# A change to a kernel

A Trainium2 kernel in Tile. Each change is traced through the code before it is run; then its result is given, and at the end why.

## The inputs

From the reference program:

~~~python
D_MODEL = 1024
BATCH = 1
SEQ = 256
DEPTH = 2
N_MIXERS = 2
N_CONV_LAYERS = (DEPTH + N_MIXERS - 1) // N_MIXERS
N_ATTN_LAYERS = DEPTH // N_MIXERS
CONV_WIDTH = 3
N_HEADS = 16
N_KV_HEADS = 4
HEAD_DIM = D_MODEL // N_HEADS
GROUP = N_HEADS // N_KV_HEADS
WINDOW = 128
BLOCK = 128
NEG_INF = -1e30
N_BUCKETS = 32
MAX_DISTANCE = 128
PEER_HEADS = 8
N_KEYS = 128
N_EXPERTS = N_KEYS * N_KEYS
PEER_TOPK = 16
QUERY_DIM = 256
SUB_DIM = QUERY_DIM // 2
PEER_CHUNK = 128
RMS_EPS = 1e-6
kernel_name = "hybrid_conv_swa_peer_encoder"
_drawn_inputs = setup_inputs
def setup_inputs(seed: int = 0) -> dict:
    key = jax.random.key(seed)
    ks = jax.random.split(key, 20)
    D = D_MODEL
    nrm = lambda k, shape, scale: jax.random.normal(k, shape, jnp.float32) * scale
    qkv_cols = (N_HEADS + 2 * N_KV_HEADS) * HEAD_DIM
    return {
        "x": nrm(ks[0], (BATCH, SEQ, D), 1.0),
        "conv_norm_g": 1.0 + nrm(ks[1], (N_CONV_LAYERS, D), 0.02),
        "conv_w_in": nrm(ks[2], (N_CONV_LAYERS, D, 3 * D), D ** -0.5),
        "conv_w": nrm(ks[3], (N_CONV_LAYERS, CONV_WIDTH, D), CONV_WIDTH ** -0.5),
        "conv_w_out": nrm(ks[4], (N_CONV_LAYERS, D, D), D ** -0.5),
        "attn_norm_g": 1.0 + nrm(ks[5], (N_ATTN_LAYERS, D), 0.02),
        "attn_w_qkv": nrm(ks[6], (N_ATTN_LAYERS, D, qkv_cols), D ** -0.5),
        "attn_sink": nrm(ks[7], (N_ATTN_LAYERS, N_HEADS), 0.5),
        "attn_w_o": nrm(ks[8], (N_ATTN_LAYERS, N_HEADS * HEAD_DIM, D), (N_HEADS * HEAD_DIM) ** -0.5),
        "rel_bias": nrm(ks[9], (N_BUCKETS, N_HEADS), 0.1),
        "ffn_norm_g": 1.0 + nrm(ks[10], (DEPTH, D), 0.02),
        "peer_w_q": nrm(ks[11], (DEPTH, D, PEER_HEADS * QUERY_DIM), D ** -0.5),
        "peer_subkeys": nrm(ks[12], (DEPTH, PEER_HEADS, 2, N_KEYS, SUB_DIM), SUB_DIM ** -0.5),
        "peer_u": nrm(ks[13], (DEPTH, N_EXPERTS, D), D ** -0.5),
        "peer_v": nrm(ks[14], (DEPTH, N_EXPERTS, D), D ** -0.5),
        "final_norm_g": 1.0 + nrm(ks[15], (D,), 0.02),
    }
def setup_inputs(seed=0):
    import zlib
    import numpy as np
    out = dict(_drawn_inputs(seed))
    spreads = {}
    factors = {'attn_norm_g': 8.0,
     'attn_sink': 8.0,
     'rel_bias': 7.997,
     'ffn_norm_g': 8.0,
     'peer_w_q': 3.693,
     'peer_subkeys': 3.701,
     'peer_u': 4.061,
     'peer_v': 3.651,
     'final_norm_g': 2.877}
    for name, (base, spread) in spreads.items():
        noise = np.random.default_rng([zlib.crc32(name.encode()), seed]).standard_normal(out[name].shape)
        drawn = base * np.exp(spread * noise) if base else spread * noise
        out[name] = __import__('jax').numpy.asarray(drawn.astype(out[name].dtype))
    for name, factor in factors.items():
        out[name] = (out[name] * factor).astype(out[name].dtype)
    return out
~~~

## The kernel

This version passes the check below. Parts that the changes do not touch are left out, as marked.

~~~python
from collections import deque
from contextlib import ExitStack
import concourse.bass as bass
import concourse.tile as tile
from concourse import mybir
from concourse._compat import with_exitstack
F32 = mybir.dt.float32
F32R = mybir.dt.float32r
BF16 = mybir.dt.bfloat16
I32 = mybir.dt.int32
U32 = mybir.dt.uint32
AF = mybir.ActivationFunctionType
ALU = mybir.AluOpType
AX = mybir.AxisListType
P = 128
T = 256
D = 1024
NT = T // P
KC = D // P
HEADS = 16
HD = 64
TOPK = 16
PH = 8
NSUB = 2 * PH
HALF = 64
EPS = 1e-6
LOW = -3.4e38
NEG = -1e30
SET, SETS, MAIN, LINE, LATE = 32, 4, 160, 16, 64 + 36
FIRST, SPREAD, WARM = 20.0, 2.6, (6, 2, 2, 2, 4, 2)
class Background:
    def __init__(self, tc):
        self.tc = tc
        self.steps = deque()
        self.behind = None
        self.left = self.credit = 0.0
        self.calls = 1
    def plan(self, cost, calls):
        self.left, self.calls, self.credit = cost, calls, 0.0
    def cost(self):
        return sum(step[0] for step in self.steps)
    def add(self, cost, f, *a):
        self.steps.append((cost, f, a))
    def pump(self):
        self.credit += self.left / max(self.calls, 1)
        self.calls -= 1
        while self.steps and (self.credit > 0 or self.steps[0][0] == 0):
            self.step()
        self.credit = min(self.credit, 0.0)
    def step(self):
        cost, f, a = self.steps.popleft()
        self.credit -= cost
        self.left -= cost
        with self.tc.issue_after(self.behind):
            f(*a)
    def drain(self):
        while self.steps:
            self.step()
@with_exitstack
def trunk_kernel(
    ctx: ExitStack,
    tc: tile.TileContext,
    x: bass.AP,
    gains: bass.AP,
    last_gain: bass.AP,
    w_in: bass.AP,
    conv_w: bass.AP,
    w_out: bass.AP,
    w_qk: bass.AP,
    w_v: bass.AP,
    sink: bass.AP,
    w_o: bass.AP,
    relb: bass.AP,
    buckets: bass.AP,
    w_q: bass.AP,
    subk: bass.AP,
    u: bass.AP,
    v: bass.AP,
    out: bass.AP,
):
    nc = tc.nc
    V, S, G, PE = nc.vector, nc.scalar, nc.gpsimd, nc.tensor
    const = ctx.enter_context(tc.tile_pool(name="const", bufs=1))
    big = ctx.enter_context(tc.tile_pool(name="big", bufs=1))
    strm = ctx.enter_context(tc.tile_pool(name="strm", bufs=2))
    ps = ctx.enter_context(tc.tile_pool(name="ps", bufs=2, space=bass.MemoryType.PSUM))
    dram = ctx.enter_context(tc.tile_pool(name="dram", bufs=1, space=bass.MemoryType.DRAM))
    ctx_four = ctx.enter_context(ExitStack())
    bg = Background(tc)
    newest = []
    def matmul(*a, **k):
        newest[:] = [PE.matmul(*a, **k).ins]
        return newest[0]
    def transpose(*a):
        newest[:] = [PE.transpose(*a).ins]
        return newest[0]
    def in_turn():
        return tc.issue_after(newest[0])
    four = []
    def four_banks(pairs):
        if not four or four[1] != pairs:
            ctx_four.close()
            pool = tc.tile_pool(name="pairs" if pairs else "single", bufs=1, space=bass.MemoryType.PSUM)
            four[:] = [ctx_four.enter_context(pool), pairs]
        return four[0]
    def bank(tag, name):
        if tag == "acc":
            return four_banks(False).tile([P, 512], F32, tag=tag, name=name, bufs=4)
        return ps.tile([P, 512], F32, tag=tag, name=name, bufs=2)
    def two_banks(name):
        return four_banks(True).tile([P, 2, 512], F32, tag="pair", name=name, bufs=2)
    xs = const.tile([P, NT, D], F32, name="xs")
    for t in range(NT):
        for h in range(2):
            nc.sync.dma_start(xs[:, t, 512 * h : 512 * h + 512], x[P * t : P * t + P, 512 * h : 512 * h + 512])
    gain = const.tile([P, 4, KC], F32, name="gain")
    nc.scalar.dma_start(gain, gains)
    ident = const.tile([P, P], F32, name="ident")
    iota2 = const.tile([P, P, 2], BF16, name="iota2")
    iota16 = const.tile([P, TOPK, 2], BF16, name="iota16")
    G.iota(ident, pattern=[[1, P]], base=0, channel_multiplier=-1, allow_small_or_imprecise_dtypes=True)
    with tc.issue_after(V.tensor_scalar(ident, ident, 0.0, None, op0=ALU.is_equal).ins):
        V.tensor_scalar(gain, gain, -1.0 / 256.0, None, op0=ALU.mult)
    G.iota(iota16, pattern=[[1, TOPK], [0, 2]], base=0, channel_multiplier=0, allow_small_or_imprecise_dtypes=True)
    G.iota(iota2, pattern=[[1, P], [0, 2]], base=0, channel_multiplier=0, allow_small_or_imprecise_dtypes=True)
    token = const.tile([P, 1], F32, name="token")
    G.iota(token, pattern=[[0, 1]], base=0, channel_multiplier=1, allow_small_or_imprecise_dtypes=True)
    place_in_set = const.tile([P, 1], F32, name="place_in_set")
    for i in range(P // SET):
        G.iota(place_in_set[SET * i : SET * i + SET], pattern=[[0, 1]], base=0, channel_multiplier=1,
               allow_small_or_imprecise_dtypes=True)
    i1T = const.tile([P, P], BF16, name="i1T")
    i2T = const.tile([P, P], BF16, name="i2T")
    gT = const.tile([P, 3, P], BF16, name="gT")
    stat = const.tile([P, 16], F32, name="stat")
    yb = const.tile([P, T], F32, name="yb")
    far = yb[:, : SETS * 2 * SET].rearrange("p (s k) -> p s k", s=SETS)
    eps = const.tile([P, 1], F32, name="eps")
    V.memset(eps, EPS * D)
    blank = const.tile([P, P], F32, name="blank")
    V.memset(blank, 0.0)
    zeros = blank.bitcast(BF16)
    S.activation(stat[:, 10:11], eps, AF.Square)
    roomy = []
    def split_tile(src, spare=False, pieces=1):
        raw = strm.tile([P, D], F32, tag="raw", name="raw", bufs=4)
        hi = strm.tile([P, D], F32R, tag="hi", name="hi", bufs=3)
        if roomy:
            roomy[0] = not roomy[0]
            spare = roomy[0]
        lo = strm.tile([P, D], F32R, tag="oh2" if spare else "lo", name="lo", bufs=2)
        n = D // pieces
        for c in (slice(n * i, n * i + n) for i in range(pieces)):
            nc.sync.dma_start(raw[:, c], src[:, c])
            bg.rounded = (G.tensor_copy if pieces > 1 else S.copy)(hi[:, c], raw[:, c]).ins
            bg.behind = V.tensor_tensor(lo[:, c], raw[:, c], hi[:, c].bitcast(F32), ALU.subtract).ins
        return hi, lo
    def keep_warm(n):
        b = bank("u", "pwarm")
        for _ in range(n):
            matmul(
                b.rearrange("p (a c) -> p a c", a=2), zeros[:, :P], zeros[:, None, :].to_broadcast([P, 2, 256]),
                start=True, stop=True,
            )
    keep_warm(WARM[0])
    order = [w_in[i] for i in range(3 * KC)] + [w_out[i] for i in range(KC)]
    for layer in range(2):
        if layer == 1:
            order += [w_qk[KC], w_qk[KC + 1], w_qk[0], w_v[0], w_v[1]] + [w_qk[c] for c in range(1, 6)]
            order += [w_o[0], w_qk[6], w_o[1], w_qk[7]] + [w_o[c] for c in range(2, KC)]
        order += [w_q[layer, i] for i in range(NSUB)]
        order += [u[layer, i] for i in range(P)] + [v[layer, i] for i in range(P)]
    order = deque(order)
    ahead = deque()
    evicted = []
    def take(n=2):
        prefetch(n)
        return ahead.popleft()
    def prefetch(n, spare=False, pieces=1):
        while order and len(ahead) < n:
            with ExitStack() as held:
                for ins in evicted:
                    held.enter_context(tc.issue_after(ins))
                ahead.append(split_tile(order.popleft(), spare, pieces))
    def cols_product(dst, w, act, nth=None):
        hi, lo = (a.rearrange("p (k c) -> p k c", k=KC) for a in w)
        if nth == 1:
            turns = [(w, k, n) for w, n in ((hi, 0), (hi, 1), (lo, 0)) for k in range(KC)]
        else:
            turns = [(lo, k, 0) for k in range(KC)] + [(hi, k, n) for k in range(KC) for n in range(2)]
        for i, (w, k, n) in enumerate(turns):
            matmul(dst, w[:, k], act[:, k, T * n : T * n + T], start=(i == 0), stop=(i == 3 * KC - 1))
    def opened(dst, w, act):
        hi, lo = (a.rearrange("p (k c) -> p k c", k=KC) for a in w)
        def run(turns, start=False, stop=False):
            for i, (w, k, n) in enumerate(turns):
                with in_turn():
                    matmul(
                        dst, w[:, k], act[:, k, T * n : T * n + T],
                        start=start and i == 0, stop=stop and i == len(turns) - 1,
                    )
        run([(w, k, 0) for k in range(4) for w in (hi, lo)], start=True)
        yield
        run([turn for k in range(4, KC) for turn in ((hi, k - 4, 1), (hi, k, 0), (lo, k, 0))])
        run([(hi, k, 1) for k in range(4, KC)], stop=True)
    chain = []
    def after_chain():
        return tc.issue_after(chain[0]) if chain else ExitStack()
    def narrow(dst, act, nth=1):
        with after_chain():
            cols_product(dst, take(), act, nth)
        chain[:] = newest
    def first_pair(b, act):
        pair = [[a.rearrange("p (k c) -> p k c", k=KC) for a in take(2 - i)] for i in range(2)]
        turns = ((0, 0, 0), (0, 1, 0), (1, 0, 0), (0, 0, 1), (1, 0, 1), (1, 1, 0))
        for n, (i, w, low) in enumerate(turns):
            for k in range(KC):
                with after_chain():
                    chain[:] = [
                        matmul(
                            b[:, i, :T], pair[i][w][:, k], act[:, k, T * low : T * low + T],
                            start=n in (0, 2) and k == 0, stop=n in (3, 5) and k == KC - 1,
                        )
                    ]
    def wide_pair(b, act, between=None):
        pair = [[a.rearrange("p (k c) -> p k c", k=KC) for a in take(2 - i)] for i in range(2)]
        def part(i, low):
            for k in range(KC):
                with after_chain():
                    chain[:] = [
                        matmul(b[:, i, :T], pair[i][1][:, k], act[:, k, :T], start=False, stop=(k == KC - 1))
                        if low else matmul(b[:, i], pair[i][0][:, k], act[:, k], start=(k == 0), stop=False)
                    ]
        part(0, False)
        if between:
            with in_turn():
                between()
        if roomy:
            prefetch(1)
            bg.pump()
        part(1, False)
        if roomy:
            prefetch(2)
        else:
            bg.pump()
        part(0, True)
        prefetch(1)
        part(1, True)
        prefetch(2)
        bg.pump()
    def sum_of_parts(dst, b):
        S.copy(dst, b[:, :, T:])
        V.tensor_tensor(dst, b[:, :, :T], dst, ALU.add)
    def rows_product(acc, w, ah, al, first, between=None):
        hi, lo = w
        cols = [slice(512 * h, 512 * h + 512) for h in range(2)]
        for t in range(NT):
            for h in range(2):
                matmul(acc[t][h], ah[:, P * t : P * t + P], lo[:, cols[h]], start=first, stop=False)
        if between:
            between()
        for t in range(NT):
            for h in range(2):
                matmul(acc[t][h], ah[:, P * t : P * t + P], hi[:, cols[h]], start=False, stop=False)
                matmul(acc[t][h], al[:, P * t : P * t + P], hi[:, cols[h]], start=False, stop=False)
    def last_rows(acc, pairs):
        def one(t, h, c=slice(0, 512), to=None, between=None):
            for n, ((hi, lo), ah, al) in enumerate(pairs):
                for a, b in ((ah, lo), (ah, hi), (al, hi)):
                    if between and n and b is lo:
                        between()
                    ins = matmul(
                        acc[t][h][:, c] if to is None else to, a[:, P * t : P * t + P],
                        b[:, 512 * h + c.start : 512 * h + c.stop],
                        start=to is not None and a is ah and b is pairs[0][0][1],
                        stop=a is al and hi is pairs[-1][0][0],
                    )
            return ins
        return acc, one
    def accumulators(name):
        return [[bank("acc", f"{name}{t}{h}") for h in range(2)] for t in range(NT)]
    def add_to_x(acc, t, h):
        c = slice(512 * h, 512 * h + 512)
        return V.tensor_tensor(xs[:, t, c], acc[t][h], xs[:, t, c], ALU.add).ins
    def room_for_squares():
        return strm.tile([P, 512], BF16, tag="gates", name="squares", bufs=2)
    def squares_of(squares, t, h):
        return S.activation(
            squares, xs[:, t, 512 * h : 512 * h + 512], AF.Square, accum_out=stat[:, 2 * t + h : 2 * t + h + 1]
        ).ins
    def scale(t0, n):
        ss = stat[:, 2 * t0 : 2 * t0 + 2 * n].rearrange("p (t h) -> p t h", h=2)
        m, a, y = (stat[:, i + t0 : i + t0 + n] for i in (4, 6, 8))
        V.scalar_tensor_tensor(m, ss[:, :, 0], eps, ss[:, :, 1], op0=ALU.add, op1=ALU.add)
        V.tensor_scalar(y.bitcast(I32), m.bitcast(I32), -0.5, float(0x5F3759DF), op0=ALU.mult, op1=ALU.add)
        for c in (3.0, 12.0, 768.0):
            if n == 1:
                V.scalar_tensor_tensor(a, y, m, y, op0=ALU.mult, op1=ALU.mult)
            else:
                V.tensor_tensor(a, y, y, ALU.mult)
                V.tensor_tensor(a, a, m, ALU.mult)
            V.scalar_tensor_tensor(y, a, -c, y, op0=ALU.add, op1=ALU.mult)
        return y
    def turned_x(n, xn, last=None, opens=None):
        parts = [(t, h) for t in range(NT) for h in range(2)]
        banks = []
        def turn(i):
            t, h = parts[i]
            banks.append(bank("acc" if t else "g", "ptr").rearrange("p (k c) -> p k c", k=4))
            for j in range(4):
                k = 4 * h + j
                turned = transpose(banks[i][:, j], xs[:, t, P * k : P * k + P], ident)
            for j in range(4):
                k = 4 * h + j
                evicted[:] = [
                    S.activation(xn[:, k, P * t : P * t + P], banks[i][:, j], AF.Copy, scale=gain[:, n, k : k + 1]).ins
                ]
            return turned
        def low(i, j0=0, j1=4):
            t, h = parts[i]
            for j in range(j0, j1):
                k = 4 * h + j
                ins = V.scalar_tensor_tensor(
                    xn[:, k, T + P * t : T + P * t + P], banks[i][:, j], gain[:, n, k : k + 1],
                    xn[:, k, P * t : P * t + P].bitcast(F32), op0=ALU.mult, op1=ALU.subtract,
                ).ins
            return ins
        if last:
            acc, one = last
            one(*parts[0])
            add_to_x(acc, *parts[0])
            one(*parts[1])
            add_to_x(acc, *parts[1])
            prefetch(1, True)
            turn(0)
            one(*parts[2])
            added = add_to_x(acc, *parts[2])
            turn(1)
            with tc.issue_after(added):
                low(0)
            low(1, 0, 2)
            def third():
                with in_turn():
                    turn(2)
            one(*parts[3], between=third)
            added = add_to_x(acc, *parts[3])
            with tc.issue_after(added):
                low(1, 2, 4)
            product = opened(opens, ahead.popleft(), xn)
            next(product)
            with in_turn():
                turn(3)
            low(2)
            low(3)
            for _ in product:
                pass
            prefetch(1)
            evicted[:] = [bg.rounded]
        else:
            for i in range(4):
                with tc.issue_after(turn(i)):
                    keep_warm(WARM[1 + i])
                if i < 2:
                    ins = low(i)
            with tc.issue_after(ins):
                prefetch(1, False, 2)
            with tc.issue_after(bg.behind):
                low(2)
                low(3)
            prefetch(2)
        with tc.issue_after(evicted[0] if last else bg.rounded):
            squares = room_for_squares()
            for part in parts:
                squares_of(squares, *part)
        scale(0, NT)
        return xn
    def factors():
        b = bank("g", "pyb")
        for t in range(NT):
            transpose(b[:, P * t : P * t + P], stat[:, 8 + t : 9 + t].to_broadcast([P, P]), ident)
        S.copy(yb, b[:, :T])
    def times_factor(dst, b, n):
        V.tensor_tensor(
            dst, b if len(b.shape) == 3 else b.rearrange("p (a t) -> p a t", a=n), yb[:, None, :].to_broadcast([P, n, T]), ALU.mult
        )
    class Scratch:
        def __init__(self, tag, name, kb=64):
            self.t = big.tile([P, kb * 256], F32, tag=tag, name=name)
            self.at = 0
        def __call__(self, *shape, dtype=F32):
            n = 1
            for s in shape:
                n *= s
            a = self.t[:, self.at : self.at + n]
            self.at += n
            assert self.at <= self.t.shape[1], self.at
            if dtype != F32:
                a = a.bitcast(dtype)
            names = "abcd"[: len(shape)]
            if len(shape) > 1:
                a = a.rearrange(
                    f"p ({' '.join(names)}) -> p {' '.join(names)}", **dict(zip(names, shape))
                )
            return a
    def conv_mixer(sc):
        cw = sc(KC, 3)
        xn = turned_x(0, big.tile([P, KC, 2 * T], F32R, tag="xa", name="xn"))
        wait_for(nc.gpsimd.dma_start(cw, conv_w).ins, [bg.rounded])
        loaded = load_buckets(sc)
        z = big.tile([P, KC, 2 * T], F32R, tag="HB", name="z")
        ring = [(sc(2, T), sc(T + 2), sc(T)) for _ in range(2)]
        for _, ch, _ in ring:
            V.memset(ch, 0.0)
        def mixed(j, b0, b1):
            cs, ch, y = ring[j % 2]
            if 0 < j < KC - 1:
                sum_of_parts(cs, b0)
                V.tensor_tensor(cs, cs, yb[:, None, :].to_broadcast([P, 2, T]), ALU.mult)
            else:
                times_factor(cs, b0 if j else b0[:, :, :T], 2)
            V.tensor_tensor(ch[:, 1 : T + 1], cs[:, 0], cs[:, 1], ALU.mult)
            V.tensor_scalar(y, ch[:, 0:T], cw[:, j, 0:1], None, op0=ALU.mult)
            V.scalar_tensor_tensor(y, ch[:, 1 : T + 1], cw[:, j, 1:2], y, op0=ALU.mult, op1=ALU.add)
            V.scalar_tensor_tensor(y, ch[:, 2 : T + 2], cw[:, j, 2:3], y, op0=ALU.mult, op1=ALU.add)
            V.tensor_tensor(y, y, yb, ALU.mult)
            V.tensor_tensor(y, b1[:, :T], y, ALU.mult)
            S.copy(z[:, j, :T], y)
            V.tensor_tensor(z[:, j, T:], y, z[:, j, :T].bitcast(F32), ALU.subtract)
        for j in range(KC):
            roomy[:] = [True] if 0 < j < KC - 1 else []
            if j == 2:
                bias_rows(*loaded)
                blank_table()
            if j in (2, 4, 6):
                blank_part(nc.gpsimd, bg.behind)
            wide = 0 < j < KC - 1
            b0, b1 = two_banks("pconv") if j < KC - 1 else bank("u", "pconv"), None
            if wide:
                wide_pair(b0, xn, (lambda: (factors(), mixed(*left))) if j == 1 else None)
            else:
                if j == 0:
                    first_pair(b0, xn)
                else:
                    for i in range(2):
                        narrow(b0[:, T * i : T * i + T], xn, None)
            b1 = bank("g", "pgate")
            narrow(b1[:, :T], xn)
            if j == 0:
                left = j, b0, b1
            else:
                mixed(j, b0, b1)
        acc = accumulators("pout")
        for k in range(KC - 2):
            rows_product(acc, take(), z[:, k, :T], z[:, k, T:], k == 0)
            if k in (0, 3):
                blank_part(nc.gpsimd, bg.behind)
        return last_rows(acc, [(take(KC - k), z[:, k, :T], z[:, k, T:]) for k in (KC - 2, KC - 1)])
    table = dram.tile([P, P * P], F32, name="table")
    cells = table.rearrange("p (f o) -> (p f) o", o=1)
    far_tables = [dram.tile([P, P * SET], F32, name=f"far_table{i}") for i in range(1, SETS)]
    far_cells = [t.rearrange("p (f o) -> (p f) o", o=1) for t in far_tables]
    set_table = dram.tile([P, P * SET], F32, name="set_table")
    set_cells = set_table.rearrange("p (f o) -> (p f) o", o=1)
    ROWS = 2048
    blanked, blanks, group, far_group = [], deque(), ([], [], []), [[] for _ in far_tables]
    def wait_for(ins, others):
        for o in others:
            tc.add_manual_dep(
                ins, o.name, mybir.DependencyInfo(mybir.DependencyClass.Sync, mybir.DependencyReason.DATA),
                reason="transfers of one table in turn",
            )
    def blank_table():
        blanked[:] = [bg.behind]
        blanks.extend(table[:, ROWS * i : ROWS * i + ROWS] for i in range(P * P // ROWS))
    def blank_small_tables():
        assert HALF * SET == ROWS
        blanks.extend(set_table[:, ROWS * i : ROWS * i + ROWS] for i in range(P * SET // ROWS))
        blanks.extend(t[:, HALF * SET : HALF * SET + ROWS] for t in far_tables)
    def blank_part(queue, *behind):
        dst = blanks.popleft().rearrange("p (a c) -> p a c", c=P)
        ins = queue.dma_start(dst, blank[:, None, :].to_broadcast([P, ROWS // P, P])).ins
        wait_for(ins, [*blanked, *behind])
        blanked[:] = [ins]
    def additions(group, columns, to, places, gates, earlier, beside=()):
        new = [] if earlier else group[:]
        for k, c in enumerate(columns):
            def one():
                new.append(
                    nc.gpsimd.indirect_dma_start(
                        to, bass.IndirectOffsetOnAxis(ap=places[:, c : c + 1], axis=0), gates[:, c : c + 1], None,
                        compute_op=ALU.add,
                    ).ins
                )
            if earlier and k < 2:
                one()
                wait_for(new[k], earlier)
            else:
                with tc.issue_after(new[0]):
                    one()
            for g in [*beside, *new[:-1]]:
                tc.declare_no_dep(new[-1], g, reason="other cells")
        group[:] = new
    def far_additions(h, i, k0=0, k1=4, behind=()):
        own = far_group[i]
        additions(
            own, range(4 * h + k0, 4 * h + k1), far_cells[i], far[:, 1 + i, :SET].bitcast(U32), far[:, 1 + i, SET:],
            () if k0 else (own[:] if h else blanked[:]),
        )
        for ins in own[k0:]:
            wait_for(ins, behind)
    def set_additions(h):
        additions(
            group[2], range(4 * h, 4 * h + 4), set_cells, far[:, 0, :SET].bitcast(U32), far[:, 0, SET:],
            group[2][:] if h else blanked[:],
        )
    bias_dram = dram.tile([HEADS, 511], F32, name="bias_dram")
    def load_buckets(sc):
        oh = sc(511)[:33]
        rb, row = sc(HEADS)[:33], sc(511)[:HEADS]
        V.memset(rb[32:33], NEG)
        for to, t in ((rb[0:32], relb), (oh, buckets)):
            wait_for(nc.gpsimd.dma_start(to, t).ins, [bg.rounded])
        return oh, rb, row
    def bias_rows(oh, rb, row):
        b = bank("g", "pbias")
        matmul(b[:HEADS, :511], rb, oh, start=True, stop=True)
        V.tensor_scalar(row, b[:HEADS, 510::-1], -1.0, None, op0=ALU.mult)
        nc.gpsimd.dma_start(bias_dram, row)
    def load_bias(sc, part):
        if part == 0:
            sc.held = sc(HEADS, 384), sc(HEADS)
            nc.scalar.dma_start(sc.held[1], bass.AP(tensor=sink.tensor, offset=sink.offset, ap=[[0, P], [1, HEADS]]))
        h = 2 * part
        nc.scalar.dma_start(
            sc.held[0][:, h : h + 2],
            bass.AP(
                tensor=bias_dram.tensor,
                offset=bias_dram.offset + h * 511,
                ap=[[1, P], [511, 2], [1, 384]],
            ),
        )
    def attention(sc, last):
        bias, sk = sc.held
        qk = sc(10, T)
        vt = sc(NT, T)
        both = big.tile([P, 2, KC, 2 * T], F32R, tag="HB", name="xo")
        bk = bank("u", "pk")
        xn, o = turned_x(2, both[:, 0], last, bk[:, :T]), both[:, 1]
        ring = [(sc(2, 2, T + 1), sc(2, 2, 2, P), sc(2, 2, 2)) for i in range(3)]
        yq = sc(T)
        def all_values(i, bv):
            hi, lo = (a.rearrange("p (k c) -> p k c", k=4) for a in take())
            for t in range(NT):
                for k in range(4):
                    xh = xn[:, 4 * i + k, P * t : P * t + P]
                    xl = xn[:, 4 * i + k, T + P * t : T + P * t + P]
                    matmul(bv[t][:, :T], xh, lo[:, k], start=(i == 0 and k == 0), stop=False)
                    matmul(bv[t][:, :T], xh, hi[:, k], start=False, stop=False)
                    matmul(bv[t][:, :T], xl, hi[:, k], start=False, stop=(i == 1 and k == 3))
        def queries(c):
            b = bank("acc" if 4 <= c < 6 else "g", "pq")
            cols_product(b[:, :T], take(), xn)
            V.tensor_tensor(qk[:, c], b[:, :T], yq, ALU.mult)
        def scores(c):
            p, _, s = ring[c % 3]
            kc = KC + c // 4
            V.tensor_copy(p[:, :, :, T], sk[:, 2 * c : 2 * c + 2, None].to_broadcast([P, 2, NT]))
            b = [bank("u", "psc").rearrange("p (t k) -> p t k", t=2) for i in range(2)]
            for t in range(NT):
                for i in range(2):
                    r = slice(HD * i, HD * i + HD)
                    matmul(b[i][:, t], qk[r, c, P * t : P * t + P], qk[r, kc], start=True, stop=True)
            for t in range(NT):
                for i in range(2):
                    j0 = 383 - P * (1 - t)
                    h = 2 * c + i
                    V.tensor_tensor_reduce(
                        p[:, i, t, :T], b[i][:, t], bias[:, h, j0 : (j0 - T if j0 >= T else None) : -1],
                        1.0, sk[:, h : h + 1], ALU.add, ALU.min, s[:, 0, i, t : t + 1],
                    )
        def softened(c):
            p, _, s = ring[c % 3]
            for t in range(NT):
                for i in range(2):
                    S.activation(
                        p[:, i, t], p[:, i, t], AF.Exp, scale=-1.0, bias=s[:, 0, i, t : t + 1],
                        accum_out=s[:, 1, i, t : t + 1],
                    )
            V.reciprocal(s[:, 1], s[:, 1])
            for t in range(NT):
                V.tensor_scalar(p[:, 0, t], p[:, 0, t], s[:, 1, 0, t : t + 1], None, op0=ALU.mult)
            S.activation(p[:, 1, 0], p[:, 1, 0], AF.Copy, scale=s[:, 1, 1, 0:1])
            V.tensor_scalar(p[:, 1, 1], p[:, 1, 1], s[:, 1, 1, 1:2], None, op0=ALU.mult)
        def turned(c):
            p, pt, _ = ring[c % 3]
            for i in range(2):
                bt = bank("u" if c >= KC - 3 else "g", "ppt").rearrange("p (t k q) -> p t k q", t=2, k=2)
                for t in range(NT):
                    for kt in range(NT):
                        transpose(bt[:, t, kt], p[:, i, t, P * kt : P * kt + P], ident)
                copied[:] = [S.copy(pt[:, i], bt).ins]
        def values(c):
            _, pt, _ = ring[c % 3]
            po = bank("g", "po")
            for t in range(NT):
                for kt in range(NT):
# ... lines 607 to 618 left out
        def project(c, between=None):
            if c == 0:
                acc[:] = accumulators("pwo")
            rows_product(acc, take(), o[:, c, :T], o[:, c, T:], c == 0, between)
        def do(f, c, *a):
            with in_turn():
                f(c, *a)
        cols_product(bk[:, T:], take(), xn, 1)
        b0 = bank("u", "pq")
        with in_turn():
            cols_product(b0[:, :T], take(), xn)
        pair = [bank("acc", f"pv{t}") for t in range(NT)]
        all_values(0, pair)
        with in_turn():
            factors()
        with tc.issue_after(evicted[0]):
            copied[:] = [S.activation(stat[:, 10:11], eps, AF.Exp).ins]
        V.tensor_scalar(yq, yb, -1.0 / 8.0, None, op0=ALU.mult)
        times_factor(qk[:, KC:], bk, 2)
        V.tensor_tensor(qk[:, 0], b0[:, :T], yq, ALU.mult)
        with in_turn():
            all_values(1, pair)
        do(queries, 1)
        for t in range(NT):
            S.activation(vt[:, t], pair[t][:, :T], AF.Copy, scale=stat[:, 8 + t : 9 + t])
        for s in range(KC + 3):
            if s in (0, 2, 4, 6, 8):
# ... lines 646 to 664 left out
    def peer(layer, last, meanwhile):
        sc = Scratch("HB", f"route{layer}")
        sk = sc(NSUB, P)
        with tc.issue_after(blanked[-1]):
            loaded = nc.gpsimd.dma_start(sk, subk[layer]).ins
        bq = bank("u", "pq")
        xr = turned_x(1 + 2 * layer, big.tile([P, KC, 2 * T], F32R, tag="HA", name=f"xr{layer}"), last, bq[:, :T])
        xn = big.tile([P, KC, 2 * T], F32R, tag="xa", name="xn")
# ... lines 673 to 675 left out
        sc.at = 32 * T
# ... lines 677 to 683 left out
        line, col = sc(P, dtype=U32), sc(P, dtype=U32)
# ... lines 685 to 692 left out
        def normed(k):
            w = whole[(k // 2) % 2]
            c = slice(k, k + 2)
            V.tensor_tensor(w, xr[:, c, :T].bitcast(F32), xr[:, c, T:].bitcast(F32), ALU.add)
            V.tensor_tensor(w, w, yb[:, None, :].to_broadcast([P, 2, T]), ALU.mult)
            S.copy(xn[:, c, :T], w)
            V.tensor_tensor(xn[:, c, T:], w, xn[:, c, :T].bitcast(F32), ALU.subtract)
        def best16(vals, idx, src, spare):
            V.max(vals[:, 0:8], src)
            V.max_index(idx[:, 0:8], vals[:, 0:8], src)
            V.match_replace(spare, vals[:, 0:8], src, LOW)
            V.max(vals[:, 8:16], spare)
            V.max_index(idx[:, 8:16], vals[:, 8:16], spare)
        def side(t, c):
            turn[0] += 1
            best16(sv[:, t, c], si[:, t, c], scores[t][:, c], rest[turn[0] % 4])
        def candidates(t, h0, h1):
# ... lines 710 to 713 left out
            V.tensor_tensor(
                to[:, :, 0:2].rearrange("p h r c -> p h (r c)"), b, a[:, :, 0:1].to_broadcast([P, n, TOPK]), ALU.add
            )
            V.tensor_tensor(
                to[:, :, 2:9],
                a[:, :, 1:8, None].to_broadcast([P, n, 7, 8]),
                b[:, :, None, 0:8].to_broadcast([P, n, 7, 8]),
                ALU.add,
            )
            V.tensor_tensor(to[:, :, 9], a[:, :, 8:16], b[:, :, 0:1].to_broadcast([P, n, 8]), ALU.add)
        def pick(t, h):
            best16(tv[:, h], tp[:, h], cand[:, h].rearrange("p r c -> p (r c)"), crest[h % 2])
# ... lines 726 to 739 left out
        def lookup(t, s, h0, h1):
            n, c = TOPK * (h1 - h0), slice(TOPK * h0, TOPK * h1)
            if s == 0:
                V.tensor_copy(
                    sib[:, 2 * h0 : 2 * h1], si[:, t, 2 * h0 : 2 * h1, :, None].to_broadcast([P, 2 * (h1 - h0), TOPK, 2])
                )
            V.tensor_tensor(
                pick16[:, :, c].rearrange("p a (k d) -> p a k d", d=2),
                ab[:, s, None, c].to_broadcast([P, TOPK, n]).rearrange("p a (k d) -> p a k d", d=2),
                iota16[:, :, None, :].to_broadcast([P, TOPK, n // 2, 2]),
                ALU.is_equal,
            )
            ids = sib.rearrange("p (h s) a d -> p s h a d", s=2)[:, s]
            for h in range(h0, h1):
                e = pick16[:, :, TOPK * h : TOPK * h + TOPK].rearrange("p a (k d) -> p a k d", d=2)
                V.tensor_tensor(e, e, ids[:, h, :, None, :].to_broadcast([P, TOPK, TOPK // 2, 2]), ALU.mult)
        def total(t, s, h0, h1):
            c = slice(TOPK * h0, TOPK * h1)
            for n in (8, 4, 2):
                V.tensor_tensor(pick16[:, 0:n, c], pick16[:, 0:n, c], pick16[:, n : 2 * n, c], ALU.add)
            V.tensor_tensor(sel[:, s, c], pick16[:, 0, c], pick16[:, 1, c], ALU.add)
        def gates(t, h0, h1):
            n = h1 - h0
            g = (sel[:, 2] if t else raw_gate).rearrange("p (h k) -> p h k", h=PH)[:, h0:h1]
            v = tv[:, h0:h1]
            V.tensor_tensor(g, v, v[:, :, 0:1].to_broadcast([P, n, TOPK]), ALU.subtract)
            S.activation(g, g, AF.Exp)
            V.tensor_reduce(small[:, 0, h0:h1], g, axis=AX.X, op=ALU.add)
            V.reciprocal(small[:, 1, h0:h1], small[:, 0, h0:h1])
            if t:
                V.tensor_tensor(g, g, small[:, 1, h0:h1, None].to_broadcast([P, n, TOPK]), ALU.mult)
            else:
                for to, at, rows, k in crossed(gate, raw_gate, h0, h1):
                    V.tensor_tensor(to, at, small[rows, 1, h0:h1, None].to_broadcast([at.shape[0], n, k]), ALU.mult)
        def crossed(to, at, h0, h1):
            to, at = (a.rearrange("p (h k) -> p h k", h=PH)[:, h0:h1] for a in (to, at))
            low, high, first, last = slice(0, HALF), slice(HALF, P), slice(0, TOPK // 2), slice(TOPK // 2, TOPK)
            yield to, at, slice(0, P), TOPK
            yield to[high, :, first], at[low, :, last], low, TOPK // 2
            yield to[low, :, last], at[high, :, first], high, TOPK // 2
        def sent(h0, h1):
            c = slice(TOPK * h0, TOPK * h1)
            V.scalar_tensor_tensor(linef[:, c], sel[:, 0, c], float(P), sel[:, 1, c], op0=ALU.mult, op1=ALU.add)
            for to, at, rows, _ in crossed(place, linef, h0, h1):
                V.tensor_scalar(to, at, float(P), token[rows], op0=ALU.mult, op1=ALU.add)
            for h in range(h0, h1):
                for i in range(2):
                    if (h, i) < (6, 1):
                        tile_additions(h, i)
        def tile_additions(h, i, parts=(0, 1), behind=()):
            for part in parts:
                c0 = TOPK * h + TOPK // 4 * (2 * i + part)
                additions(
                    group[i], range(c0, c0 + TOPK // 4), cells, place, gate,
                    () if part else (group[i][:] if h else blanked[:]), group[1 - i],
                )
                for ins in group[i][-4:]:
                    wait_for(ins, behind)
        def in_lanes():
            behind = listed[:]
            for n in range(6):
                set_additions(n)
                tile_additions(*[(6, 1), (7, 0), (7, 1)][n // 2], parts=(n % 2,), behind=behind)
                behind = group[2][:]
        def with_far_sets():
            behind = group[2][:]
            set_additions(6)
            far_additions(0, 0, 0, 2, behind)
            behind = group[2][:]
            set_additions(7)
            far_additions(0, 0, 2, 4, behind)
            far_additions(0, 1, 0, 4, behind)
            landed[:] = group[2]
# ... lines 813 to 815 left out
            def quarters(a):
                return a[:n].rearrange("p (h g k) -> p g h k", g=4, k=4)
# ... lines 818 to 827 left out
        def turned():
            b = bank("g", "psel").rearrange("p (s q) -> p s q", s=4)
            for s in range(3):
                transpose(b[:, s], sel[:, s], ident)
            S.copy(i1T, b[:, 0])
            S.copy(i2T, b[:, 1])
            r = beyond
            V.tensor_copy(gT[:, 0], b[:, 2])
            V.tensor_tensor(r, b[:, 2], gT[:, 0], ALU.subtract)
            V.tensor_copy(gT[:, 1], r)
            V.tensor_tensor(gT[:, 2], r, gT[:, 1], ALU.subtract)
# ... lines 839 to 860 left out
        def compared(c4):
            q = qT[(c4 // 4) % 2]
            for t in range(NT):
                b = bank("g", "psc4").rearrange("p (c n) -> p c n", c=4)
                for c in range(4):
                    matmul(b[:, c], q[:, c, P * t : P * t + P], sk[:, c4 + c], start=True, stop=True)
# ... lines 867 to 873 left out
        for c in range(0, NSUB, 2):
            q = qT[(c // 4) % 2][:, c % 4 : c % 4 + 2]
            b = two_banks("pq") if c else bq
            if c == 2:
                roomy[:] = [True]
# ... lines 879 to 895 left out
        def first_picks():
            compared(NSUB - 4)
            for h0, h1 in ((2, 4), (4, PH)):
                for c in range(2 * h0, 2 * h1):
                    bg.add(1.4, side, 0, c)
                routed(0, h0, h1)
            bg.plan(bg.cost(), HALF // 2 - 4)
        def second_tile():
            for c in range(NSUB):
                bg.add(1.4, side, 1, c)
            routed(1, 0, PH)
        def lines(half, t0):
            return LATE - HALF if half else LINE if t0 < SET else HALF
        def one_hots(half, t0, made):
            oh1 = strm.tile([P, 4, P, 2], BF16, tag="oh1", name="oh1", bufs=2)
            oh2 = strm.tile([P, 4, 4, HALF, 2], BF16, tag="oh2", name="oh2", bufs=2)
            made[t0] = oh1, oh2
            def pairs(a, n):
                return a[:, t0 : t0 + 8].rearrange("p (a t) -> p a t", t=2)[:, :, None, :].to_broadcast([P, 4, n, 2])
            V.tensor_tensor(oh1, iota2[:, None].to_broadcast([P, 4, P, 2]), pairs(i1T, P), ALU.is_equal)
            n = lines(half, t0)
            keys = iota2[:, None, HALF * half : HALF * half + n]
            V.tensor_tensor(oh2[:, 0, :, :n], keys.to_broadcast([P, 4, n, 2]), pairs(i2T, n), ALU.is_equal)
            for j in range(3):
                V.tensor_tensor(oh2[:, 1 + j, :, :n], oh2[:, 0, :, :n], pairs(gT[:, j], n), ALU.mult)
        def spread(half, t0, made):
            hm, (oh1, oh2), n = halves[half], made.pop(t0), lines(half, t0)
            def times(b, c):
                V.tensor_tensor(hm[:, :n, c], b.rearrange("p t i -> p i t"), hm[:, :n, c], ALU.mult)
            if n == HALF:
                b = bank("g", "pg").rearrange("p (t i) -> p t i", t=8)
                for t in range(8):
                    for j in range(3):
# ... lines 929 to 934 left out
            for t1 in range(0, 8, m):
                b = bank("g", "pg")[:, : 3 * m * n].rearrange("p (t j i) -> p t j i", t=m, j=3)
                for t in range(t1, t1 + m):
                    matmul(b[:, t - t1], oh1[:, t // 2, :, t % 2], oh2[:, 1:, t // 2, :n, t % 2], start=True, stop=True)
# ... lines 939 to 941 left out
                else:
                    g = strm.tile([P, m, n], F32, tag="gates", name="sums", bufs=2)
# ... lines 944 to 961 left out
        halves = [
            big.tile([P, HALF, T], F32, tag="HA", name="hm0"),
# ... lines 964 to 966 left out
        def far_pump():
            if far_steps:
                h, i = far_steps.popleft()
                far_additions(h, i, behind=landed if h == 1 and i < 2 else far_group[0] if (h, i) == (0, 2) else ())
        for half, hm in enumerate(halves):
            if half == 1:
                spread_half(0)
                bg.plan(bg.cost(), HALF - 4)
            for j in range(0, HALF, 2):
                if half == 0 and j == HALF - 2:
                    roomy.clear()
                if half == 0 and j == HALF // 2:
                    bg.drain()
                    second_tile()
                    bg.plan(bg.cost(), HALF // 2 + 14)
                wide = half == 0 or j < HALF - 2
                if half == 0 and j == 2:
                    blank_small_tables()
                if half == 0 and j % 4 == 0 and blanks:
                    with tc.issue_after(bg.rounded):
                        blank_part(nc.scalar)
                b = two_banks("ph") if wide else bank("u", "ph")
                if wide:
                    wide_pair(b, xn)
                else:
                    for i in range(2):
                        narrow(b[:, T * i : T * i + T], xn)
                        bg.pump()
                if wide:
                    sum_of_parts(hm[:, j : j + 2], b)
                    S.activation(hm[:, j : j + 2], hm[:, j : j + 2], AF.Gelu)
# ... lines 998 to 1010 left out
        def load_gates(j):
            g = strm.tile([P, 2, MAIN], F32, tag="gates", name="gates", bufs=2)
            def load(t, c, n):
                return nc.scalar.dma_start(g[:, :, c : c + n], t[:, n * j : n * j + 2 * n].rearrange("p (a t) -> p a t", a=2)).ins
# ... lines 1015 to 1028 left out
            if j >= HALF:
                n = 3 if j >= LATE else 2
                f = strm.tile([P, n, 2, SET], F32, tag="oh1" if n == 3 else "far_gates", name="far_gates", bufs=2)
# ... lines 1032 to 1042 left out
        def gated(j, behind):
            for c, g in gates_of.pop(j):
                h = halves[j // HALF][:, j % HALF : j % HALF + 2, c]
                if c.start:
                    h, g = h.rearrange("p a (s t) -> p a s t", t=SET), g.rearrange("p s a t -> p a s t")
                with tc.issue_after(behind):
                    ins = V.tensor_tensor(h, h, g, ALU.mult).ins
            return ins
        def split_pair(j):
            a = aring[:, (j // 2) % 4]
            src = halves[j // HALF][:, j % HALF : j % HALF + 2].rearrange("p a t -> p (a t)")
            copied[:] = [S.copy(a[:, 0], src).ins]
            return V.tensor_tensor(a[:, 1], src, a[:, 0].bitcast(F32), ALU.subtract).ins
        kept, held = (2, 3)[layer], []
# ... lines 1057 to 1063 left out
        for j in range(0, P, 2):
# ... lines 1065 to 1077 left out
            parts = [(a[:, 0, c], a[:, 1, c]) for c in (slice(0, T), slice(T, 2 * T))]
            for i, part in enumerate(parts):
                if j + i >= P - kept:
                    held.append((take(1 + (not held)), *part))
# ... lines 1082 to 1090 left out
    held = []
    def prepare_attention(part):
        if part == 0:
            held.append(Scratch("HA", "mix1"))
        if part < PH:
            load_bias(held[0], part)
        elif part == PH:
            V.tensor_scalar(held[0].held[1], held[0].held[1], -1.0, None, op0=ALU.mult)
# ... lines 1099 to 1101 left out
    def last_row(part):
        if part == 8:
            row = held[0][0]
            with tc.issue_after(bg.behind):
                V.tensor_scalar(row, row, -16.0, None, op0=ALU.mult)
        if part == 0:
            sc = Scratch("HA", "last")
            held.append((sc(D), sc(NT, D)))
            nc.scalar.dma_start(
                held[0][0], bass.AP(tensor=last_gain.tensor, offset=last_gain.offset, ap=[[0, P], [1, D]])
            )
# ... lines 1113 to 1118 left out
    def weighed(t, c):
        return V.tensor_tensor(y[:, t, c], xs[:, t, c], row[:, c], ALU.mult).ins
    def stored(queue, t, c):
        queue.dma_start(out[P * t : P * t + P, c], y[:, t, c])
    def by_scalar_engine(t, c, queue):
        done = S.activation(y[:, t, c], y[:, t, c], AF.Copy, scale=root[:, t : t + 1]).ins
        stored(queue, t, c)
        return done
    def by_vector_engine(t, c, queue):
        V.scalar_tensor_tensor(y[:, t, c], xs[:, t, c], root[:, t : t + 1], row[:, c], op0=ALU.mult, op1=ALU.mult)
        stored(queue, t, c)
    def rooted(t, sums):
        m, r, a = total[:, t : t + 1], root[:, t : t + 1], stat[:, 14 + t : 15 + t]
        root_of[:] = [S.activation(a, sums[-1], AF.Sqrt, bias=part[:, t : t + 1]).ins]
        V.tensor_tensor(m, sums[-1], part[:, t : t + 1], ALU.add)
        V.reciprocal(r, a)
        V.scalar_tensor_tensor(a, r, m, r, op0=ALU.mult, op1=ALU.mult)
        return V.scalar_tensor_tensor(r, a, -3.0, r, op0=ALU.add, op1=ALU.mult).ins
    squares = room_for_squares()
    sums, root_of = [[], []], []
    with tc.issue_after(bg.rounded):
        S.activation(stat[:, 10:11], eps, AF.Sqrt)
    for n, (t, c) in enumerate(ends):
        h = c.start // 512
        if c.start == 768:
            b = bank("u", "pend")[:, :T]
            one(t, h, slice(T, 512), b)
            added = V.tensor_tensor(xs[:, t, c], b, xs[:, t, c], ALU.add).ins
# ... lines 1147 to 1172 left out
def _bucket_rows():
    import numpy as np
    steps = [1, 2, 3, 4, 5, 6, 7, 8, 12, 16, 23, 32, 46, 64, 91]
    rows = np.zeros((33, 511), np.float32)
    for r in range(-255, 256):
        b = sum(abs(r) >= s for s in steps) + (16 if r > 0 else 0)
        rows[b if abs(r) <= 128 else 32, r + 255] = 1.0
    return rows
def _layout(a):
    import numpy as np
    c = np.ascontiguousarray
    def cols(w):
        n = w.shape[1] // P
        return w.reshape(KC, P, n, P).transpose(2, 1, 0, 3).reshape(n, P, D)
    w_in = cols(a["conv_w_in"][0])
# ... lines 1188 to 1215 left out
def kernel(**inputs):
# ... lines 1217 to 1221 left out
    for name, a in _layout({k: _np.asarray(w) for k, w in inputs.items()}).items():
        arrays[f"in_{name}"] = a
        args.append(nc.dram_tensor(f"in_{name}", a.shape, mybir.dt.from_np(a.dtype), kind="ExternalInput").ap())
    out = nc.dram_tensor("out_0", (T, D), F32, kind="ExternalOutput").ap()
# ... lines 1226 to 1230 left out
~~~

## The check

Each version is built for the chip and then run in the instruction-level simulator with its race detector on. The run must end, and the outputs must be finite and agree with the reference within bounds. A version can fail by a data race, a semaphore race, a deadlock, NaN or inf, wrong values, a read of memory that it has not written, or a refusal by the build. The simulator fills memory that was never written with NaN and refuses most reads of bytes that still belong to an earlier tile. Tile gives a tile its slot at its first write; tiles of one tag take their slots in the order in which the code first writes them, while other ready work may be reordered; a deadlock over slots is found when the kernel is built. The race detector takes semaphore waits and drains, with what follows from them, as order. Queue order serves between TensorE's matmuls and transposes, except in the row-tile case below; on another engine it does not order a compute instruction's write after an earlier compute instruction's read, whatever the distance. It also counts as data races, when nothing orders them, two engines on one PSUM bank and 32-partition quadrant, reads included; two matmuls from different row tiles of one tiling mode into one bank and quadrant; and two Pool instructions in which different Q7 cores both read or both write the same 16 partitions, the cores being counted from each operand's start partition. A wait on an engine's compute instruction covers its earlier compute instructions. Most reads of SBUF or PSUM bytes last written under another tensor's name are refused, padding included.

## Change 1, to the kernel above

~~~diff
--- before.py
+++ after.py
@@ -218,7 +218,7 @@
                 with after_chain():
                     chain[:] = [
                         matmul(
-                            b[:, i, :T], pair[i][w][:, k], act[:, k, T * low : T * low + T],
+                            b[i][:, :T], pair[i][w][:, k], act[:, k, T * low : T * low + T],
                             start=n in (0, 2) and k == 0, stop=n in (3, 5) and k == KC - 1,
                         )
                     ]
@@ -381,7 +381,7 @@
         S.copy(yb, b[:, :T])
     def times_factor(dst, b, n):
         V.tensor_tensor(
-            dst, b if len(b.shape) == 3 else b.rearrange("p (a t) -> p a t", a=n), yb[:, None, :].to_broadcast([P, n, T]), ALU.mult
+            dst, b.rearrange("p (a t) -> p a t", a=n), yb[:, None, :].to_broadcast([P, n, T]), ALU.mult
         )
     class Scratch:
         def __init__(self, tag, name, kb=64):
@@ -417,7 +417,8 @@
                 sum_of_parts(cs, b0)
                 V.tensor_tensor(cs, cs, yb[:, None, :].to_broadcast([P, 2, T]), ALU.mult)
             else:
-                times_factor(cs, b0 if j else b0[:, :, :T], 2)
+                for i, b in enumerate([b0] if j else b0):
+                    times_factor(cs if j else cs[:, i : i + 1], b if j else b[:, :T], 2 if j else 1)
             V.tensor_tensor(ch[:, 1 : T + 1], cs[:, 0], cs[:, 1], ALU.mult)
             V.tensor_scalar(y, ch[:, 0:T], cw[:, j, 0:1], None, op0=ALU.mult)
             V.scalar_tensor_tensor(y, ch[:, 1 : T + 1], cw[:, j, 1:2], y, op0=ALU.mult, op1=ALU.add)
@@ -434,11 +435,12 @@
             if j in (2, 4, 6):
                 blank_part(nc.gpsimd, bg.behind)
             wide = 0 < j < KC - 1
-            b0, b1 = two_banks("pconv") if j < KC - 1 else bank("u", "pconv"), None
+            b0, b1 = two_banks("pconv") if wide else bank("u", "pconv"), None
             if wide:
                 wide_pair(b0, xn, (lambda: (factors(), mixed(*left))) if j == 1 else None)
             else:
                 if j == 0:
+                    b0 = b0, bank("g", "pconv")
                     first_pair(b0, xn)
                 else:
                     for i in range(2):
~~~

### Trace

1. The hunks, in order.
   - `first_pair`: the output becomes `b[i][:, :T]`, so `b` is now a sequence of two `[P, 512]` tiles.
   - `times_factor`: the three-dimensional branch is gone, and `b` is always rearranged from `p (a t)`.
   - `mixed`: the j = 0 and j = 7 branch becomes a loop over `[b0]` or over the pair.
   - `conv_mixer` loop: `two_banks("pconv")` is taken only when `wide`. For j = 0, `b0` is a "u" tile plus a new "g" tile.

2. `first_pair` shapes. At n = 0, i = 0 writes `b[0][:, :256]`, with start at k = 0. At n = 2, i = 1 writes `b[1][:, :256]`, with start at k = 0. Stops fall at n = 3 (i = 0) and n = 5 (i = 1). Each group has its own 2 KiB bank, so neither start clears the other's bits. The groups stay separate, as they did in the two halves of the pair tile.

3. `times_factor` and `mixed` shapes. For j = 0, `cs[:, i : i + 1]` is [P, 1, 256], `b[:, :T]` rearranged with a = 1 is [P, 1, 256], and yb broadcasts to [P, 1, 256]. For j = 7, `[b0]` gives one trip with the full [P, 512] viewed as [P, 2, 256], as before. VectorE takes one PSUM input per instruction here, which the Trainium skill's PSUM page allows. The printed call in attention passes `bk`, two-dimensional. Any calls in left-out lines cannot be judged.

4. Tuple parsing. `two_banks(...) if wide else bank(...), None` binds as (conditional), None. At j = 0, b0 is a "u" tile, then `b0 = b0, bank("g", "pconv")`. At j = 7, `narrow` writes its two halves. No fault in the names.

5. The four-bank pool. `turned_x` puts its t = 1 parts in "acc" tiles. Before, the switch to "pairs" came at j = 0; now `four_banks(True)` is first called at j = 1. The switch merely moves later, and j = 0 does not need that pool. Total PSUM is still 2 + 2 + 4 = 8 banks, so space closes.

6. Tag "u", bufs=2. The earlier `pwarm` tiles have only matmul writes and no later reader, so they free after those matmuls. At j = 0 one "u" tile is held until `mixed(0)`. No other "u" tile appears for j = 1 to 6, so "u" cannot block.

7. Tag "g", bufs=2. First writes in code order, starting in `turned_x(0, ...)`: `ptr` for part (0,0), then `ptr` for part (0,1). Their readers are the `S.activation` copies and `low(0)`, `low(1)`, none of which uses yb. Both slots come free. Next come `pconv` (the new tile, written by `first_pair` at n = 2), `pgate` for j = 0 (written by `narrow(b1[:, :T], xn)`), then `pyb`, from `factors()` inside `wide_pair` of j = 1.

8. Can `pyb` get a slot? At its first write, the transpose in `factors`, the slots hold `pconv` and `pgate`. The only reader of `pconv` is `times_factor(cs[:, 1:2], b[:, :T], 1)`, in `mixed(*left)`. The only reader of `pgate` is `V.tensor_tensor(y, b1[:, :T], y, ALU.mult)`, in the same call. The lambda is `(factors(), mixed(*left))`, so both come after `factors` in the code.

9. Could the scheduler run those readers first? The first reads yb: `yb[:, None, :].to_broadcast(...)`. The printed writer before it is `S.copy(yb, b[:, :T])` in `factors`, which reads `pyb`. The second takes `y` after `V.tensor_tensor(y, y, yb, ALU.mult)`, also on yb. Moving them before that copy would break a read-after-write dependency. The chain is therefore: `pyb` transpose waits for a "g" slot; the slot waits for `mixed(0)`; `mixed(0)` waits for yb; yb waits for the `pyb` transpose.

10. Does the same count hold in the version before? There, j = 0 kept its product in a "pair" tile. "g" held only `pgate`, leaving the second slot for `pyb`. The count was two live tiles of two, and is now three. This difference comes wholly from `b0 = b0, bank("g", "pconv")`.

11. Later places, briefly. For j = 2, `pbias` and `pgate` share "g" with readers free of such a cycle. For j = 7, "u" holds `pconv` and "g" holds `pgate`, as before.

12. Weighing. Operand shapes, accumulation groups and bank totals all close. The slot cycle on tag "g" holds on every schedule, because it rests on first-write order and a true data dependency through yb. It is met while slots are allocated at build, before any value is computed. The expected outcome is a deadlock over PSUM slots at `factors()` of j = 1.

Verdict before the run: it deadlocks (chance of passing: 3 in 100).

### Result

The version deadlocked.

~~~text
DeadlockException: Deadlock detected!
Tile pyb_329 (needed by I-330, InstMatmult from kernel.py::95) is waiting for a slot of tag 'g' of pool 'ps' (bufs=2); all of that tag's slots are held by pconv_224, pgate_273.
Tile hi_436 (needed by I-439, InstTensorCopy from kernel.py::155) is waiting for a slot of tag 'hi' (without tag= or offset=, a tile's tag is its name) of pool 'strm' (bufs=3); all of that tag's slots are held by hi_344, hi_358, hi_422.
Tile raw_536 (needed by I-539, InstDMACopy from kernel.py::154) is waiting for a slot of tag 'raw' (without tag= or offset=, a tile's tag is its name) of pool 'strm' (bufs=4); all of that tag's slots are held by raw_435, raw_449, raw_508, raw_522.
If the tiles on a line above must be live at the same time, raise bufs= for their tag or give some of them another tag.
  line 1228, in kernel: with tile.TileContext(nc) as tc:
~~~

## Trying a fix

Steps 7 to 10 found this fault. The first line of the message has `pyb_329` waiting on tag 'g' of pool 'ps' (bufs=2), held by `pconv_224` and `pgate_273`, whose readers in `mixed` follow `factors`. The second bank must come from another tag; "u" has one free.

~~~diff
--- before.py
+++ after.py
@@ -441,5 +441,5 @@
             else:
                 if j == 0:
-                    b0 = b0, bank("g", "pconv")
+                    b0 = b0, bank("u", "pconv")
                     first_pair(b0, xn)
                 else:
~~~

With both `pconv` tiles on "u", tag "g" holds only `pgate` when `pyb` needs a slot, so `factors` can run and `mixed(0)` frees the rest. The new count is two live tiles of two on "u". The earlier `pwarm` tiles have no reader, and the next printed "u" tile is first written at j = 7. PSUM stays at eight banks. The lines on `hi` and `raw` look like followers of the first wait; a second fault there is the remaining risk. Chance of passing: 93 in 100.

The patched version passed the check.

The run confirms that the build finds slots for all tiles and that the check passes; the patched version was not run on a chip. The patch cures the fault for the check, since the cycle over slots is gone. It keeps the two single banks at j = 0 and gives up no part of the change. By count, moving the `pgate` tile of j = 0 to "u" would also free a slot, so the "must" of the try is too strong: the second `pconv` tile could then stay on "g". That was not tried.

## Why change 1 failed

The rule is Tile's slot behaviour: a tile gets its slot at its first write, in code order within a tag, and a slot frees only after the last use of the tile in it. A tile needed to produce a value cannot wait for tiles whose readers need that value. Before the change the j = 0 products stood in a "pair" tile, which left one "g" slot for `pyb`.

On a chip. The build stops while the instructions are being ordered, so no program exists and nothing reaches a chip.

The trace in hindsight. The forecast was right, with the right cause. Steps 8 and 9 decided it, with the first-write order of step 7 and the count of step 10, and they hold. Step 3 left open the calls of `times_factor` in left-out lines; the patched version keeps the changed helper and passes, which settles that doubt for the check. Its pass also agrees with step 5, the later switch of the four-bank pool. Step 6 counted one "u" tile held until `mixed(0)`; the repair makes it two, which also fits.

To carry over. When a change puts a long-held tile under another tag, in PSUM or in SBUF, count the tiles of that tag live at the same time up to the tile's last reader, and check whether that reader needs a value produced through one more tile of the same tag.
